# A change to a kernel

A Trainium2 kernel in Tile. Each change is traced through the code before it is run; then its result is given, and at the end why.

## The inputs

From the reference program:

~~~python
D_MODEL = 1024
BATCH = 1
SEQ = 512
DEPTH = 1
DEC_BATCH = 8
DEC_SEQ = 8
PAST_LEN = 1024
PAGE_SIZE = 128
CHUNK = 128
A_WIDTH = D_MODEL
A_GROUPS = 8
A_GDIM = A_WIDTH // A_GROUPS
N_HEADS = 16
HEAD_DIM = 64
N_KV_HEADS = 4
Q_PER_KV = N_HEADS // N_KV_HEADS
WINDOW = 128
N_BUCKETS = 32
MAX_DISTANCE = 128
D_FF = -(-8 * D_MODEL // (3 * 256)) * 256
DEEPNORM_ALPHA = (2 * DEPTH) ** 0.25
DEEPNORM_BETA = (8 * DEPTH) ** -0.25
LN_EPS = 1e-5
NEG_INF = -1e30
O_U = 0
O_V = O_U + A_WIDTH
O_Q = O_V + A_WIDTH
O_K = O_Q + N_HEADS * HEAD_DIM
O_VV = O_K + N_KV_HEADS * HEAD_DIM
O_G = O_VV + N_KV_HEADS * HEAD_DIM
IN_WIDTH = O_G + 2 * D_MODEL
kernel_name = "hybrid_gmlp_swa_sink_decoder_step"
_drawn_inputs = setup_inputs
def setup_inputs(seed: int = 0) -> dict:
    key = jax.random.key(seed)
    ks = jax.random.split(key, 24)
    f32 = jnp.float32
    nrm = lambda k, shp, sc: jax.random.normal(k, shp, f32) * sc
    return {
        "x_prompt": nrm(ks[0], (BATCH, SEQ, D_MODEL), 1.0),
        "x_sample": nrm(ks[1], (DEC_BATCH, DEC_SEQ, D_MODEL), 1.0),
        "cache_swa_k": nrm(ks[2], (DEPTH, DEC_BATCH, WINDOW, N_KV_HEADS, HEAD_DIM), 1.0),
        "cache_swa_v": nrm(ks[3], (DEPTH, DEC_BATCH, WINDOW, N_KV_HEADS, HEAD_DIM), 1.0),
        "rel_bias": nrm(ks[4], (N_BUCKETS, N_HEADS), 0.5),
        "w_in": nrm(ks[5], (DEPTH, D_MODEL, IN_WIDTH), D_MODEL ** -0.5),
        "ln_v_g": 1.0 + nrm(ks[6], (DEPTH, A_WIDTH), 0.05),
        "ln_v_b": nrm(ks[7], (DEPTH, A_WIDTH), 0.02),
        "w_s": nrm(ks[8], (DEPTH, A_GROUPS, CHUNK, CHUNK), CHUNK ** -0.5),
        "b_s": 1.0 + nrm(ks[9], (DEPTH, A_GROUPS, CHUNK), 0.1),
        "sinks": nrm(ks[10], (DEPTH, N_HEADS), 0.5),
        "w_pa": nrm(ks[11], (DEPTH, A_WIDTH, D_MODEL), A_WIDTH ** -0.5),
        "w_pb": nrm(ks[12], (DEPTH, N_HEADS * HEAD_DIM, D_MODEL), (N_HEADS * HEAD_DIM) ** -0.5),
        "w_o": nrm(ks[13], (DEPTH, D_MODEL, D_MODEL), DEEPNORM_BETA * D_MODEL ** -0.5),
        "ln1_g": 1.0 + nrm(ks[14], (DEPTH, D_MODEL), 0.05),
        "ln1_b": nrm(ks[15], (DEPTH, D_MODEL), 0.02),
        "w_gate": nrm(ks[16], (DEPTH, D_MODEL, D_FF), D_MODEL ** -0.5),
        "w_up": nrm(ks[17], (DEPTH, D_MODEL, D_FF), D_MODEL ** -0.5),
        "w_down": nrm(ks[18], (DEPTH, D_FF, D_MODEL), DEEPNORM_BETA * D_FF ** -0.5),
        "ln2_g": 1.0 + nrm(ks[19], (DEPTH, D_MODEL), 0.05),
        "ln2_b": nrm(ks[20], (DEPTH, D_MODEL), 0.02),
    }
def setup_inputs(seed=0):
    import zlib
    import numpy as np
    out = dict(_drawn_inputs(seed))
    spreads = {}
    factors = {'ln_v_b': 2.873,
     'b_s': 3.162,
     'sinks': 27.002,
     'ln1_b': 2.772,
     'ln2_b': 2.951,
     'rel_bias': 3.268}
    for name, (base, spread) in spreads.items():
        noise = np.random.default_rng([zlib.crc32(name.encode()), seed]).standard_normal(out[name].shape)
        drawn = base * np.exp(spread * noise) if base else spread * noise
        out[name] = __import__('jax').numpy.asarray(drawn.astype(out[name].dtype))
    for name, factor in factors.items():
        out[name] = (out[name] * factor).astype(out[name].dtype)
    return out
~~~

## The kernel

This version passes the check below. Parts that the changes do not touch are left out, as marked.

~~~python
import math
from contextlib import ExitStack
import numpy as np
import concourse.bacc as bacc
import concourse.bass as bass
import concourse.tile as tile
from concourse import mybir
from concourse.bass_utils import run_bass_kernel_spmd
F32 = mybir.dt.float32
F32R = mybir.dt.float32r
I32 = mybir.dt.int32
AF = mybir.ActivationFunctionType
ALU = mybir.AluOpType
AX = mybir.AxisListType
P = 128
D = 1024
KC = D // P
NP = 512
NS = 64
NT = NP + NS
HB = NT // 2
NB = NP // P
H = 16
HD = 64
G = 4
DB = 8
DS = 8
W = 128
SK = W + DS
DFF = 2816
FC = DFF // P
ALPHA = 2.0 ** 0.25
EPS = 1e-5
NEG = -1e30
NBKT = 32
NBIAS = W + DS * SK
def _bucket(n):
    n = np.maximum(np.asarray(n, np.int32), 0)
    half = NBKT // 2
    nf = np.maximum(n, 1).astype(np.float32)
    large = half + (
        np.log(nf / np.float32(half)) / np.float32(math.log(128 / half)) * np.float32(NBKT - half)
    ).astype(np.int32)
    return np.where(n < half, n, np.minimum(large, NBKT - 1))
def _bias_selector():
    sel = np.zeros((NBKT + 1, NBIAS), np.float32)
    i = np.arange(W)
    sel[_bucket(-i % W), i] = 1.0
    t = np.arange(DS)[:, None]
    j = np.arange(SK)[None, :]
    dist = (t + W - j).reshape(-1)
    ok = (dist >= 0) & (dist < W)
    col = W + np.arange(DS * SK)
    sel[_bucket(dist)[ok], col[ok]] = 1.0
    sel[NBKT, col[~ok]] = NEG
    return sel
FILLS = [tuple(x) for x in "q3 u0 k1 q4 q5 u1 q6 q7 u2 u3 u4 u5 u6 u7 g0 g1".split()]
FILLS = [(k, int(c)) for k, c in FILLS]
HALVES = ((0, 0, HB), (1, HB, NT))
EARLY = ((0, 0, 2 * P), (1, 2 * P, NT))
class Builder:
    def __init__(self, ctx, tc, I, O):
        self.tc, self.nc, self.I, self.O = tc, tc.nc, I, O
        pool = lambda name, bufs, **k: ctx.enter_context(tc.tile_pool(name=name, bufs=bufs, **k))
        self.pk = pool("pk", 1)
        self.px = pool("px", 1)
        self.pc = pool("pc", 22)
        self.pr = pool("pr", 5)
        self.ps_ = pool("psg", 2)
        self.praw = pool("praw", 3)
        self.phi = pool("phi", 4)
        self.plo = pool("plo", 4)
        self.pst = pool("pst", 4)
        self.pd = pool("pd", 1, space=bass.MemoryType.DRAM)
        self.unit_no, self.raws, self.pieces = 0, [], []
    def C(self, shape, dt, name):
        return self.pc.tile([P] + shape, dt, tag="c", name=name)
    def R(self, shape, dt, name):
        return self.pr.tile([P] + shape, dt, tag="r", name=name)
    def SG(self, name):
        return self.ps_.tile([P, NT], F32, tag="sg", name=name)
    def PS(self, name):
        return self.pp.tile([P, 2, 512], F32, tag="ps", name=name)
    def bank(self, name):
        return self.pb.tile([P, 512], F32, tag="b", name=name)
    def ST(self, n, name):
        return self.pst.tile([P, n], F32, tag=name, name=name)
    def split(self, hi, lo, src):
        self.nc.scalar.copy(out=hi, in_=src)
        return self.nc.vector.tensor_tensor(out=lo, in0=src, in1=hi.bitcast(F32), op=ALU.subtract)
    def fetch(self, n, parts=1):
        while len(self.raws) <= min(n, self.I["wall"].shape[0] - 1):
            i = len(self.raws)
            raw = self.praw.tile([P, 1024], F32, tag="raw", name=f"raw{i}")
            for w in range(parts):
                s = slice(w * 1024 // parts, (w + 1) * 1024 // parts)
                self.nc.sync.dma_start(out=raw[:, s], in_=self.I["wall"][i][:, s])
            self.raws.append(raw)
    def convert(self, n, parts=1, roomy=()):
        while len(self.pieces) <= min(n, self.I["wall"].shape[0] - 1):
            i = len(self.pieces)
            self.fetch(i + 2)
            if i in roomy:
                hi, lo = (self.C([1024], F32R, f"{x}{i}") for x in ("hi", "lo"))
            else:
                hi = self.phi.tile([P, 1024], F32R, tag="hi", name=f"hi{i}")
                lo = self.plo.tile([P, 1024], F32R, tag="lo", name=f"lo{i}")
            for w in range(parts):
                s = slice(w * 1024 // parts, (w + 1) * 1024 // parts)
                self.last_split = self.split(hi[:, s], lo[:, s], self.raws[i][:, s])
            self.pieces.append((hi, lo))
    def unit(self, a, parts=1, ahead=1):
        n = self.unit_no
        self.unit_no += 1
        self.convert(n + ahead, parts)
        f = lambda t: t.rearrange("p (a b) -> p a b", a=a)
        return tuple(f(t) for t in self.pieces[n])
    def mm(self, out, l, r, start, stop):
        self.last_mm = self.nc.tensor.matmul(out, l, r, start=start, stop=stop)
    def fm(self, ps, u, act, blocks=HALVES, ks=range(KC)):
        wh, wl = u
        for k in ks:
            xh, xl = act(k)
            for w, xs in ((wh, (xh, xl)), (wl, (xh,))):
                for b, t0, t1 in blocks:
                    for i, x in enumerate(xs):
                        self.mm(
                            ps[:, b, : t1 - t0], w[:, k, :], x[:, t0:t1],
                            k == 0 and w is wh and i == 0, k == KC - 1 and w is wl,
                        )
    def tm(self, out, act, wh, wl, t, first, last):
        xh, xl, xs = act
        if t < NB:
            s = slice(t * P, (t + 1) * P)
            self.mm(out, xh[:, s], wh, first, False)
            self.mm(out, xh[:, s], wl, False, False)
            self.mm(out, xl[:, s], wh, False, last)
        else:
            self.mm(out, xs, wh, first, False)
            self.mm(out, xs, wl, False, last)
    def rstd(self, mv, r, n):
        self.nc.gpsimd.tensor_scalar_add(r[:n], mv[:n, 1:2], EPS)
        self.nc.gpsimd.tensor_tensor(out=r[:n], in0=r[:n], in1=self.mhalf[:n], op=ALU.pow)
    def stats(self, st, z, n, half):
        if half == 0:
            st = self.pst.tile([P, 12], F32, tag="lnst", name="lnst", bufs=6)
        self.nc.vector.bn_stats(
            out=st[:n, 6 * half : 6 * half + 6], in_=z[:n, 512 * half : 512 * half + 512])
        return st
    def layer_norm(self, st, z, n, g, b):
        nc = self.nc
        mv = self.ST(2, "lnmv")
        r = self.ST(1, "lnr")
        nc.vector.bn_aggr(out=mv[:n], in_=st[:n].rearrange("p (a b) -> p a b", a=2))
        self.rstd(mv, r, n)
        nc.vector.scalar_tensor_tensor(
            out=z[:n], in0=z[:n], scalar=mv[:n, 0:1], in1=g[:n], op0=ALU.subtract, op1=ALU.mult)
        nc.vector.scalar_tensor_tensor(
            out=z[:n], in0=z[:n], scalar=r[:n], in1=b[:n], op0=ALU.mult, op1=ALU.add)
    def bcast(self, dst, src):
        self.nc.sync.dma_start(out=dst, in_=src.to_broadcast([P, src.shape[-1]]))
    def build(self):
        psum = lambda name, bufs: self.tc.tile_pool(
            name=name, bufs=bufs, space=bass.MemoryType.PSUM, reuse_waits="tile")
        with psum("pp0", 3) as self.pp, psum("pb0", 2) as self.pb:
            self.constants()
            self.projections_and_attention()
        with psum("pp", 4) as self.pp:
            self.sample_first()
            self.gmlp()
            self.merge()
            self.output_projection()
            self.ffn()
        with psum("pb", 8) as self.pb:
            self.ffn_down()
    def constants(self):
        nc = self.nc
        self.ident = self.pk.tile([P, P], F32, name="ident")
        ones = self.SG("ones")
        nc.gpsimd.memset(ones[:, :P], 1.0)
        nc.vector.memset(ones[:, P : P + 1], 1.0)
        nc.scalar.copy(out=ones[:, P + 1 : P + 2], in_=ones[:, P : P + 1])
        nc.gpsimd.affine_select(
            out=self.ident[:], in_=ones[:, :P], pattern=[[1, P]], compare_op=ALU.is_equal,
            fill=0.0, base=0, channel_multiplier=-1)
        self.mhalf = self.pk.tile([P, 1], F32, name="mhalf")
        nc.gpsimd.memset(self.mhalf[:], -0.5)
    def warm_up(self):
        z = self.C([512], mybir.dt.bfloat16, "zero")
        self.nc.vector.memset(z[:], 0.0)
        ps = self.bank("warm")
        for _ in range(10):
            self.mm(ps, z[:, :P], z[:], True, True)
    def load_x(self):
        nc, xT = self.nc, self.I["xT"]
        r = [self.C([2, NT], F32, f"xraw{i}") for i in range(4)]
        self.xraw = [r[k // 2][:, k % 2] for k in range(KC)]
        nc.sync.dma_start(out=r[0][:, 0], in_=xT[:, 0])
        self.fetch(0, parts=2)
        nc.sync.dma_start(out=r[0][:, 1], in_=xT[:, 1])
        self.bias_lookup()
        nc.sync.dma_start(out=r[1][:], in_=xT[:, 2:4])
        self.fetch(1)
        nc.sync.dma_start(out=r[2][:], in_=xT[:, 4:6])
        nc.sync.dma_start(out=r[3][:], in_=xT[:, 6:8])
        self.fetch(2)
    def xact(self, k):
        return self.X[:, k, :NT], self.X[:, k, NT:]
    def bias_lookup(self):
        nc = self.nc
        n1 = NBKT + 1
        self.rb = rb = self.pk.tile([P, H], F32, name="rb")
        self.bout = []
        self.sel = sel = [self.C([w], F32, f"bsel{w}") for w in (512, NBIAS - 512)]
        nc.gpsimd.memset(rb[:n1], 1.0)
        nc.sync.dma_start(out=rb[:NBKT], in_=self.I["rel_bias"])
        nc.sync.dma_start(out=sel[0][:n1], in_=self.I["bias_sel"][:, :512])
    def bias_products(self, part):
        nc = self.nc
        n1 = NBKT + 1
        sel = self.sel[part]
        w = sel.shape[1]
        out = self.C([w], F32, f"bout{part}")
        self.bout.append(out)
        for c in range(0, w, 512):
            o = self.bank(f"bias{part}_{c}")[:H, : min(512, w - c)]
            self.mm(o, self.rb[:n1], sel[:n1, c : min(c + 512, w)], True, True)
            nc.vector.tensor_copy(out=out[:H, c : min(c + 512, w)], in_=o)
    def bias_tables(self):
        nc = self.nc
        cd = self.pd.tile([H, W, W], F32, name="circ")
        out0 = self.bout[0]
        nc.sync.dma_start(out=cd, in_=out0[:H, :W].unsqueeze(1).to_broadcast([H, W, W]))
        self.Bsel = [self.C([8, P], F32, f"Bsel{i}") for i in range(2)]
        for i in range(2):
            src = bass.AP(cd.tensor, cd.offset + 8 * i * W * W, [[W - 1, P], [W * W, 8], [1, P]])
            nc.sync.dma_start(out=self.Bsel[i][:], in_=src)
    def sample_bias(self):
        nc = self.nc
        sd = self.pd.tile([H, DS * SK], F32, name="samp")
        out0, out1 = self.bout
        self.bias_s = self.misc[:, 768:904]
        nc.sync.dma_start(out=sd[:, : 512 - W], in_=out0[:H, W:])
        nc.sync.dma_start(out=sd[:, 512 - W :], in_=out1[:H])
        nc.sync.dma_start(out=self.bias_s, in_=sd.rearrange("h (t j) -> (h t) j", t=DS))
    def evac_k(self, ps, c):
        nc = self.nc
        self.kt += [self.C([2, NT], F32R, f"kt{2 * c + i}") for i in range(2)]
        for i in range(2):
            t = self.kt[2 * c + i]
            s = slice(64 * i, 64 * i + 64)
            f = lambda a: a.rearrange("p (b c) -> p b c", b=2)
            hi = f(t[s, 0])
            for o in range(2):
                oo = slice(64 * o, 64 * o + 64)
                nc.scalar.copy(out=f(t[oo, 0]), in_=ps[s, :, :HB])
            for o in range(2):
                oo = slice(64 * o, 64 * o + 64)
                nc.vector.tensor_tensor(
                    out=f(t[oo, 1]), in0=ps[s, :, :HB], in1=hi.bitcast(F32), op=ALU.subtract)
        nc.scalar.copy(out=self.kraw[:, c, :], in_=ps[:, 1, HB - 192 : HB])
    def evac_q(self, ps, c):
        nc = self.nc
        t = self.C([2, NT], F32R, f"qs{c}")
        self.qs[c] = t
        f = lambda a: a.rearrange("p (b c) -> p b c", b=2)
        for i in range(2):
            s = slice(64 * i, 64 * i + 64)
            o = slice(64 - 64 * i, 128 - 64 * i)
            nc.scalar.activation(out=f(t[s, i]), in_=ps[s, :, :HB], func=AF.Copy, scale=HD ** -0.5)
            nc.vector.scalar_tensor_tensor(
                out=f(t[o, i]), in0=ps[s, :, :HB], scalar=HD ** -0.5, in1=f(t[s, i]).bitcast(F32),
# ... lines 273 to 308 left out
    def new_rows(self, name, rows):
        o = self.O[name]
        for b in range(DB):
            self.nc.sync.dma_start(out=o[b, W - DS :], in_=rows[DS * b : DS * b + DS])
    def key_outputs(self):
        nc = self.nc
        kout = self.SG("kout")
        ps = self.PS("pskout")
        for c in range(2):
            nc.tensor.transpose(ps[:, 0, P * c : P * c + P], self.kraw[:, c, :P], self.ident[:])
            nc.tensor.transpose(ps[:NS, 0, 256 + P * c : 256 + P * c + P], self.kraw[:, c, P:], self.ident[:])
        nc.scalar.copy(out=kout[:, :256], in_=ps[:, 0, :256])
        nc.scalar.copy(out=kout[:NS, 256:512], in_=ps[:NS, 0, 256:512])
        nc.sync.dma_start(out=self.O["swa_k_prompt"], in_=kout[:, :256])
        self.new_rows("swa_k_sample", kout[:, 256:512])
# ... lines 324 to 349 left out
        sg = self.sinks[:, 4 * g : 4 * g + 4]
# ... lines 351 to 362 left out
    def attention_turn(self, g, n, pr):
# ... lines 364 to 368 left out
        pt = self.R([2, 512], F32R, f"pt{g}_{n}")
# ... lines 370 to 372 left out
        pc = self.R([2, 512], F32R, f"pc{g}_{n}")
# ... lines 374 to 379 left out
        return [(pc, n), (pt, n - 1)]
    def attention_values(self, g, n, parts):
        nc = self.nc
        po = self.bank(f"po{g}_{n}")
# ... lines 384 to 388 left out
        nc.scalar.copy(out=bot[:HD, :512], in_=po[HD:])
# ... lines 390 to 410 left out
    def sample_scores(self, kc):
        nc = self.nc
        S = self.C([DB, SK], F32, "samS")
# ... lines 414 to 445 left out
        ps = self.PS("pst")
# ... lines 447 to 476 left out
    def projections_and_attention(self):
        nc = self.nc
        self.X = self.px.tile([P, KC, 2 * NT], F32R, tag="x", name="X")
# ... lines 480 to 488 left out
        tiles = [self.PS(f"ps0_{c}") for c in range(2)]
# ... lines 490 to 519 left out
        for i, (g, n) in enumerate(blocks):
# ... lines 521 to 530 left out
            elif i + 1 < len(blocks):
                S = self.sample_scores(kc)
# ... lines 533 to 540 left out
    def sample_first(self):
        S, vc = self.sample
        turned = self.sample_turn(S)
        self.sample_rest = lambda: self.sample_values(vc, *turned)
    def run(self, gen):
        for _ in gen:
            pass
    def column_tile(self, kind, c):
        ps = self.PS(f"ps{kind}{c}")
        u = self.unit(KC)
        self.fm(ps, u, self.xact, ks=range(7))
        yield
        self.fm(ps, u, self.xact, ks=range(7, KC))
# ... lines 554 to 587 left out
    def gate(self, ps, j):
        if j % 2 == 0:
            self.T.append(self.C([2, NT], F32, f"T{j}"))
        return self.nc.scalar.activation(
            out=self.T[j // 2][:, j % 2].rearrange("p (b c) -> p b c", b=2), in_=ps[:, :, :HB],
            func=AF.Sigmoid)
    def gmlp(self):
        nc = self.nc
        lng = self.C([D], F32, "lnvg")
        lnb = self.C([D], F32, "lnvb")
        self.bcast(lng[:], self.I["ln_v_g"])
        self.bcast(lnb[:], self.I["ln_v_b"])
        ws = self.C([8, P], F32, "ws")
        nc.sync.dma_start(out=ws[:], in_=self.I["wsT"])
        nc.gpsimd.affine_select(
            out=ws[:], in_=ws[:], pattern=[[0, 8], [1, P]], compare_op=ALU.is_ge, fill=0.0, base=0,
            channel_multiplier=-1)
        bs = self.C([8, P], F32, "bs")
        self.bcast(bs.rearrange("p g t -> p (g t)"), self.I["b_s"])
        wd = self.C([8, NS], F32, "wd")
        nc.gpsimd.memset(wd[:NS], 0.0)
        for b in range(DB):
            nc.sync.dma_start(
                out=wd[DS * b : DS * b + DS, :, DS * b : DS * b + DS], in_=self.I["wsT"][:DS, :, :DS])
        nc.gpsimd.affine_select(
            out=wd[:NS], in_=wd[:NS], pattern=[[0, 8], [1, NS]], compare_op=ALU.is_ge, fill=0.0, base=0,
            channel_multiplier=-1)
        v = [self.R([D], F32, f"v{t}") for t in range(NB + 1)]
        st = [None] * (NB + 1)
        for half in range(2):
            s = slice(512 * half, 512 * half + 512)
            acc = self.accumulators(f"v{half}")
            for n in range(4):
                wh, wl = self.unit(2)
                for t in range(NB + 1):
                    for i in range(2):
                        k = 2 * n + i
                        self.tm(acc[t], (*self.xact(k), self.XS[:, k, :]), wh[:, i], wl[:, i], t, k == 0, k == KC - 1)
                if n == 0 and half == 0:
                    self.sample_rest()
            for t in range(NB):
                nc.scalar.activation(out=v[t][:, s], in_=acc[t], func=AF.Gelu_apprx_tanh)
                st[t] = self.stats(st[t], v[t], P, half)
            low = self.SG(f"vlow{half}")
            nc.scalar.copy(out=low[:NS, :512], in_=acc[NB][NS:])
            nc.vector.tensor_tensor(out=low[:NS, :512], in0=acc[NB][:NS], in1=low[:NS, :512], op=ALU.add)
            nc.scalar.activation(out=v[NB][:NS, s], in_=low[:NS, :512], func=AF.Gelu_apprx_tanh)
            st[NB] = self.stats(st[NB], v[NB], NS, half)
        with self.tc.issue_after(self.turned.ins):
            for t in self.u:
                nc.scalar.activation(out=t[:], in_=t[:], func=AF.Gelu_apprx_tanh)
        for t in range(NB + 1):
            n = P if t < NB else NS
            self.layer_norm(st[t], v[t], n, lng, lnb)
        nc.sync.dma_start(out=self.O["gmlp_v_sample"], in_=v[NB][:NS])
        self.v, self.ws, self.wd, self.bs = v, ws, wd, bs
    def accumulators(self, name):
        t = [self.PS(f"acc_{name}_{i}") for i in range(3)]
        return [t[i // 2][:, i % 2, :] for i in range(NB + 1)]
    def spatial_gate(self, g):
        nc = self.nc
        cs = slice(P * g, P * g + P)
        ps = self.PS(f"sgu{g}")
        for c in range(NB):
            self.mm(ps[:, 0, P * c : P * c + P], self.v[c][:, cs], self.ws[:, g], True, True)
        self.mm(ps[:, 1, :NS], self.v[NB][:NS, cs], self.wd[:NS, g], True, True)
        y = self.SG(f"ya{g}")
        f = lambda a: a.rearrange("p (c t) -> p c t", c=NB)
        nc.vector.tensor_tensor(
            out=f(y[:, :NP]), in0=f(ps[:, 0]), in1=self.bs[:, g].unsqueeze(1).to_broadcast([P, NB, P]),
            op=ALU.add)
        f = lambda a: a.rearrange("p (b t) -> p b t", b=DB)
        nc.vector.tensor_tensor(
            out=f(y[:, NP:]), in0=f(ps[:, 1, :NS]),
            in1=self.bs[:, g, :DS].unsqueeze(1).to_broadcast([P, DB, DS]), op=ALU.add)
        nc.vector.tensor_tensor(out=y[:], in0=y[:], in1=self.u[g // 2][:, g % 2], op=ALU.mult)
        t = self.C([2, NT], F32R, f"yA{g}")
        self.split(t[:, 0], t[:, 1], y[:])
        return t
    def merge(self):
        nc = self.nc
        half = lambda a: a.rearrange("p (b c) -> p b c", b=2)
        def gate(j, name, sg):
            ps = self.PS(f"ps{name}{j}")
            self.fm(ps, self.unit(KC), self.xact)
            return nc.scalar.activation(out=half(sg), in_=ps[:, :, :HB], func=AF.Sigmoid)
        def product(j, name, y):
            ps = self.PS(f"ps{name}{j}")
            self.fm(ps, self.unit(KC), lambda k: (y[k][:, 0], y[k][:, 1]))
            return ps
        yA = []
        for t in self.T:
            nc.scalar.activation(out=t[:], in_=t[:], func=AF.Sigmoid)
        for j in range(2, 8):
            ps = self.PS(f"psga{j}")
            self.fm(ps, self.unit(KC), self.xact)
            copied = self.gate(ps, j)
            if j == 2:
                self.key_outputs()
            for g in range(len(yA), min(8, max(0, 3 * j - 10))):
                yA.append(self.spatial_gate(g))
        T = [t[:, i] for t in self.T for i in range(2)]
        for j in range(8):
            ps = product(j, "pa", yA)
            with self.tc.issue_after(self.last_split.ins):
                nc.vector.tensor_tensor(out=half(T[j]), in0=ps[:, :, :HB], in1=half(T[j]), op=ALU.mult)
        with self.tc.issue_after(copied.ins):
            for n, src in (("swa_k_sample", "cache_k"), ("swa_v_sample", "cache_v")):
                nc.scalar.dma_start(out=self.O[n][:, : W - DS], in_=self.I[src][:, DS:])
        yB = []
        for j in range(8):
            t = self.C([2, NT], F32R, f"yBs{j}")
            self.split(t[:, 0], t[:, 1], self.yB[j // 2][:, j % 2])
            yB.append(t)
        self.m = []
        for j in range(8):
            sg = self.SG(f"gb{j}")
            gate(j, "gb", sg[:])
            ps = product(j, "pb", yB)
            nc.vector.tensor_tensor(out=half(sg[:]), in0=ps[:, :, :HB], in1=half(sg[:]), op=ALU.mult)
            nc.gpsimd.tensor_tensor(out=sg[:], in0=sg[:], in1=T[j], op=ALU.add)
            self.m.append(self.stacked(sg, f"m{j}"))
    def stacked(self, src, name):
        nc = self.nc
        t = self.C([2 * NT], F32R, name)
        nc.scalar.copy(out=t[:, :NT], in_=src[:])
        nc.vector.tensor_tensor(
            out=t[:, NT + NS :], in0=src[:, :NP], in1=t[:, :NP].bitcast(F32), op=ALU.subtract)
        nc.vector.tensor_tensor(
            out=t[:, NT : NT + NS], in0=src[:, NP:], in1=t[:, NP:NT].bitcast(F32), op=ALU.subtract)
        return t
    def tmact(self, t):
        return t[:, :NP], t[:, NT + NS :], t[:, NP : NP + 2 * NS]
    def residual(self, t, z, acc, s):
        nc = self.nc
        if t < NB:
            nc.vector.scalar_tensor_tensor(
                out=z[:, s], in0=z[:, s], scalar=ALPHA, in1=acc, op0=ALU.mult, op1=ALU.add)
        else:
            low = self.SG("low")
            nc.scalar.copy(out=low[:NS, :512], in_=acc[NS:])
            nc.vector.scalar_tensor_tensor(
                out=z[:NS, s], in0=z[:NS, s], scalar=ALPHA, in1=low[:NS, :512], op0=ALU.mult, op1=ALU.add)
            nc.vector.tensor_tensor(out=z[:NS, s], in0=z[:NS, s], in1=acc[:NS], op=ALU.add)
    def output_projection(self):
        nc = self.nc
        lng = self.C([D], F32, "ln1g")
        lnb = self.C([D], F32, "ln1b")
        self.bcast(lng[:], self.I["ln1_g"])
        self.bcast(lnb[:], self.I["ln1_b"])
        z = [self.R([D], F32, f"z{t}") for t in range(NB + 1)]
        for t in range(NB + 1):
            n = P if t < NB else NS
            nc.sync.dma_start(out=z[t][:n], in_=self.I["xtok"][t * P : t * P + n])
        self.x1T = self.px.tile([P, KC, 2 * NT], F32R, tag="x", name="x1T")
        acc = self.accumulators("o0")
        for n in range(4):
            wh, wl = self.unit(2, ahead=int(n < 3))
            for t in range(NB + 1):
                for i in range(2):
                    k = 2 * n + i
                    self.tm(acc[t], self.tmact(self.m[k]), wh[:, i], wl[:, i], t, k == 0, k == KC - 1)
        st = [None] * (NB + 1)
        rows = [P] * NB + [NS]
        for t in range(NB + 1):
            self.residual(t, z[t], acc[t], slice(0, 512))
            st[t] = self.stats(None, z[t], rows[t], 0)
        n = self.unit_no
        self.convert(n + 6, roomy=range(n, n + 4))
        us = [self.unit(2) for _ in range(4)]
        def turn(t, pt=None):
            n = rows[t]
            if pt is None:
                pt = self.PS(f"x1t{t}")
                pt = pt[:, 0], pt[:, 1]
            for k in range(KC):
                nc.tensor.transpose(
                    pt[k // 4][:, n * (k % 4) : n * (k % 4) + n], z[t][:n, P * k : P * k + P], self.ident[:n, :n])
            for c in range(2):
                src = pt[c][:, : 4 * n].rearrange("p (k t) -> p k t", k=4)
                hi = self.x1T[:, 4 * c : 4 * c + 4, t * P : t * P + n]
                lo = self.x1T[:, 4 * c : 4 * c + 4, NT + t * P : NT + t * P + n]
                self.split(hi, lo, src)
        order = (0, 1, 2, NB, 3)
        for i, t in enumerate(order):
            ps = self.PS(f"acc_o1_{t}")
            for k in range(KC):
                wh, wl = us[k // 2]
                self.tm(ps[:, 0], self.tmact(self.m[k]), wh[:, k % 2], wl[:, k % 2], t, k == 0, k == KC - 1)
            self.residual(t, z[t], ps[:, 0], slice(512, 1024))
            self.stats(st[t], z[t], rows[t], 1)
            self.layer_norm(st[t], z[t], rows[t], lng, lnb)
            if i in (2, 3):
                turn(order[i - 2])
        self.turn = turn
        self.x1 = z
    def ffn(self):
        nc = self.nc
        half = lambda a: a.rearrange("p (b c) -> p b c", b=2)
        act = lambda k: (self.x1T[:, k, :NT], self.x1T[:, k, NT:])
        self.h = []
        def finish(j, pg, pu):
            sg = self.SG(f"silu{j}")
            nc.scalar.activation(out=half(sg[:]), in_=pg[:, :, :HB], func=AF.Silu)
            nc.vector.tensor_tensor(out=half(sg[:]), in0=pu[:, :, :HB], in1=half(sg[:]), op=ALU.mult)
            self.h.append(self.stacked(sg, f"h{j}"))
        us = [self.unit(KC, ahead=0) for _ in range(4)]
        ps = [self.PS(f"ffn0_{i}") for i in range(4)]
        spare = [p[:, 1] for p in ps]
        turns = [(2, (spare[0], spare[3])), (NB, (spare[1][:, :256], spare[1][:, 256:])),
                 (3, (spare[0], spare[2]))]
        for i in range(4):
            self.fm(ps[i], us[i], act, blocks=EARLY[:1])
            if i < 3:
                self.turn(*turns[i])
        for i in range(4):
            self.fm(ps[i], us[i], act, blocks=EARLY[1:])
            if i % 2:
                sg = self.SG(f"silu{i // 2}")
                for b, t0, t1 in EARLY:
                    s = slice(t0, t1)
                    nc.scalar.activation(out=sg[:, s], in_=ps[i - 1][:, b, : t1 - t0], func=AF.Silu)
                    nc.vector.tensor_tensor(
                        out=sg[:, s], in0=ps[i][:, b, : t1 - t0], in1=sg[:, s], op=ALU.mult)
                self.h.append(self.stacked(sg, f"h{i // 2}"))
        for j in range(2, FC):
            pg = self.PS(f"psg{j}")
            self.fm(pg, self.unit(KC), act)
            pu = self.PS(f"psup{j}")
            self.fm(pu, self.unit(KC), act)
            finish(j, pg, pu)
    def ffn_down(self):
        nc = self.nc
        lng = self.px.tile([P, 2, D], F32, tag="x", name="ln2")
        self.bcast(lng[:, 0], self.I["ln2_g"])
        self.bcast(lng[:, 1], self.I["ln2_b"])
        nu = FC // 2
        banks = lambda name, n: [self.bank(f"{name}_{i}") for i in range(n)]
        acc = banks("d0", NB + 1)
        for n in range(nu):
            wh, wl = self.unit(2)
            for t in range(NB + 1):
                for i in range(2):
                    k = 2 * n + i
                    self.tm(acc[t], self.tmact(self.h[k]), wh[:, i], wl[:, i], t, k == 0, k == FC - 1)
        st = [None] * (NB + 1)
        rows = [P] * NB + [NS]
        for t in range(NB + 1):
            self.residual(t, self.x1[t], acc[t], slice(0, 512))
            st[t] = self.stats(None, self.x1[t], rows[t], 0)
        *acc, spare = banks("d1", NB + 2)
        t3 = [acc[NB - 1][:, :256], spare[:, :256]]
        last = 4
        for n in range(nu - last):
            wh, wl = self.unit(2)
            for t in range(NB + 1):
                for i in range(2):
                    k = 2 * n + i
                    act = self.tmact(self.h[k])
                    if t != NB - 1:
                        self.tm(acc[t], act, wh[:, i], wl[:, i], t, k == 0, False)
                        continue
                    for j in range(2):
                        c = slice(256 * j, 256 * j + 256)
                        self.tm(t3[j], act, wh[:, i, c], wl[:, i, c], t, k == 0, False)
        us = [self.unit(2) for _ in range(last)]
        def rest(t, out, c):
            for k in range(2 * (nu - last), FC):
                wh, wl = us[k // 2 - (nu - last)]
                self.tm(out, self.tmact(self.h[k]), wh[:, k % 2, c], wl[:, k % 2, c], t,
                        False, k == FC - 1)
        for t in (NB, 0, 1, 2):
            rest(t, acc[t], slice(0, 512))
            self.residual(t, self.x1[t], acc[t], slice(512, 1024))
            n = rows[t]
            self.stats(st[t], self.x1[t], n, 1)
            self.layer_norm(st[t], self.x1[t], n, lng[:, 0], lng[:, 1])
            dst = self.O["y_prompt"][t * P : t * P + n] if t < NB else self.O["y_sample"]
            nc.sync.dma_start(out=dst, in_=self.x1[t][:n])
        t, z = NB - 1, self.x1[NB - 1]
        s3 = self.pk.tile([P, 18], F32, name="lnst3")
        nc.vector.tensor_copy(out=s3[:, :6], in_=st[t][:, :6])
        for i in range(2):
            c = slice(256 * i, 256 * i + 256)
            rest(t, t3[i], c)
            zc = slice(512 + 256 * i, 768 + 256 * i)
            self.residual(t, z, t3[i], zc)
            nc.vector.bn_stats(out=s3[:, 6 * i + 6 : 6 * i + 12], in_=z[:, zc])
        self.last_norm(s3, z, lng[:, 0], lng[:, 1], self.O["y_prompt"][t * P :])
    def last_norm(self, st, z, g, b, dst):
# ... lines 878 to 882 left out
        self.rstd(mv, r, P)
        for c, queue in ((slice(0, 416), nc.scalar), (slice(416, 832), nc.sync)):
            nc.vector.scalar_tensor_tensor(
                out=z[:, c], in0=z[:, c], scalar=mv[:, 0:1], in1=g[:, c], op0=ALU.subtract, op1=ALU.mult)
            nc.vector.scalar_tensor_tensor(
                out=z[:, c], in0=z[:, c], scalar=r[:], in1=b[:, c], op0=ALU.mult, op1=ALU.add)
            sent = queue.dma_start(out=dst[:, c], in_=z[:, c])
        c = slice(832, D)
        nc.gpsimd.tensor_scalar(
            out=q[:], in0=mv[:, 0:1], scalar1=r[:], scalar2=-1.0, op0=ALU.mult, op1=ALU.mult)
        nc.scalar.activation(out=z[:, c], in_=z[:, c], func=AF.Identity, bias=q[:], scale=r[:])
        nc.gpsimd.tensor_tensor(out=z[:, c], in0=z[:, c], in1=g[:, c], op=ALU.mult)
        nc.gpsimd.tensor_tensor(out=z[:, c], in0=z[:, c], in1=b[:, c], op=ALU.add)
        with self.tc.issue_after(sent.ins):
            nc.sync.dma_start(out=dst[:, c], in_=z[:, c])
def _weights(w_in, w_pa, w_pb, w_o, w_gate, w_up, w_down):
    units = []
    def fm(w):
        units.append(w.reshape(KC, P, P).transpose(1, 0, 2).reshape(P, 1024))
    def tm(w):
        n = w.shape[1]
        a = 1024 // n
        w = w.reshape(-1, a, P, n).transpose(0, 2, 1, 3)
        units.extend(w.reshape(-1, P, 1024))
    o_v, o_q, o_k, o_av, o_g = 1024, 2048, 3072, 3328, 3584
    col = lambda o, c: w_in[:, o + P * c : o + P * c + P]
    tm(np.concatenate([col(o_k, 0), col(o_q, 0)], 1))
    fm(col(o_q, 1))
    tm(w_in[:, o_av:o_g])
    fm(col(o_q, 2))
    start = {"q": o_q, "k": o_k, "u": 0, "g": o_g}
    for kind, c in FILLS:
        fm(col(start[kind], c))
    for i in range(2):
        tm(w_in[:, o_v + 512 * i : o_v + 512 * i + 512])
    for j in range(2, 8):
        fm(col(o_g, j))
    for j in range(8):
        fm(w_pa[:, P * j : P * j + P])
    for j in range(8):
        fm(col(o_g + D, j))
        fm(w_pb[:, P * j : P * j + P])
    for i in range(2):
        tm(w_o[:, 512 * i : 512 * i + 512])
    for j in range(FC):
        fm(w_gate[:, P * j : P * j + P])
        fm(w_up[:, P * j : P * j + P])
    for i in range(2):
        tm(w_down[:, 512 * i : 512 * i + 512])
    return np.stack(units)
_OUTS = {
    "y_prompt": ((NP, D), (1, NP, D)),
    "y_sample": ((NS, D), (DB, DS, D)),
    "swa_k_prompt": ((W, G * HD), (1, 1, W, G, HD)),
    "swa_v_prompt": ((W, G * HD), (1, 1, W, G, HD)),
    "swa_k_sample": ((DB, W, G * HD), (1, DB, W, G, HD)),
    "swa_v_sample": ((DB, W, G * HD), (1, DB, W, G, HD)),
    "gmlp_v_sample": ((NS, D), (1, DB, DS, D)),
}
def layouts(x_prompt, x_sample, cache_swa_k, cache_swa_v, rel_bias, w_in, ln_v_g, ln_v_b, w_s, b_s, sinks,
            w_pa, w_pb, w_o, ln1_g, ln1_b, w_gate, w_up, w_down, ln2_g, ln2_b):
    x = np.concatenate([x_prompt.reshape(NP, D), x_sample.reshape(NS, D)], 0)
    ck = cache_swa_k[0]
    a = {
        "xT": x.T.reshape(KC, P, NT).transpose(1, 0, 2),
        "xtok": x,
        "wall": _weights(w_in[0], w_pa[0], w_pb[0], w_o[0], w_gate[0], w_up[0], w_down[0]),
        "kcT": ck.reshape(2, 4, W, G, HD).transpose(0, 4, 1, 3, 2).reshape(P, 4, G, W),
        "vcT": cache_swa_v[0].reshape(DB, W, G * HD).transpose(1, 0, 2),
        "cache_k": ck.reshape(DB, W, G * HD),
        "cache_v": cache_swa_v[0].reshape(DB, W, G * HD),
        "rel_bias": rel_bias,
        "bias_sel": _bias_selector(),
        "wsT": w_s[0].transpose(2, 0, 1),
        "b_s": b_s[0].reshape(1, 8 * P),
        "sinks": sinks[0].reshape(1, H),
        "sinks_p": np.repeat(sinks[0], DS).reshape(P, 1),
    }
    for n, v in (("ln_v_g", ln_v_g), ("ln_v_b", ln_v_b), ("ln1_g", ln1_g), ("ln1_b", ln1_b),
                 ("ln2_g", ln2_g), ("ln2_b", ln2_b)):
        a[n] = v[0].reshape(1, D)
    return {k: np.ascontiguousarray(v) for k, v in a.items()}
def program(arrays):
    nc = bacc.Bacc("TRN2", target_bir_lowering=False, num_devices=1)
    I = {
        n: nc.dram_tensor(f"in_{n}_dram", v.shape, mybir.dt.from_np(v.dtype), kind="ExternalInput").ap()
        for n, v in arrays.items()
    }
    O = {
        n: nc.dram_tensor(f"out_{n}_dram", s, F32, kind="ExternalOutput").ap()
        for n, (s, _) in _OUTS.items()
    }
    with tile.TileContext(nc) as tc, ExitStack() as ctx:
        Builder(ctx, tc, I, O).build()
    return nc
def kernel(**inputs):
    arrays = layouts(**{k: np.asarray(v) for k, v in inputs.items()})
    nc = program(arrays)
    r = run_bass_kernel_spmd(nc, [{f"in_{n}_dram": v for n, v in arrays.items()}], core_ids=[0])
    return tuple(r.results[0][f"out_{n}_dram"].reshape(s) for n, (_, s) in _OUTS.items())
~~~

## The check

Each version is built for the chip and then run in the instruction-level simulator with its race detector on. The run must end, and the outputs must be finite and agree with the reference within bounds. A version can fail by a data race, a semaphore race, a deadlock, NaN or inf, wrong values, a read of memory that it has not written, or a refusal by the build. The simulator fills memory that was never written with NaN and refuses most reads of bytes that still belong to an earlier tile. Tile gives a tile its slot at its first write; tiles of one tag take their slots in the order in which the code first writes them, while other ready work may be reordered; a deadlock over slots is found when the kernel is built.

## Change 1, to the kernel above

~~~diff
--- before.py
+++ after.py
@@ -66,7 +66,8 @@
         self.px = pool("px", 1)
         self.pc = pool("pc", 22)
         self.pr = pool("pr", 5)
-        self.ps_ = pool("psg", 2)
+        self.ps_ = pool("psg", 4)
+        self.pt = pool("pt", 2)
         self.praw = pool("praw", 3)
         self.phi = pool("phi", 4)
         self.plo = pool("plo", 4)
@@ -115,6 +116,45 @@
         self.convert(n + ahead, parts)
         f = lambda t: t.rearrange("p (a b) -> p a b", a=a)
         return tuple(f(t) for t in self.pieces[n])
+    def weight_group(self):
+        nc = self.nc
+        n = self.unit_no
+        self.unit_no += 2
+        self.fetch(n + 2)
+        q = lambda t, i: t[:, 512 * i : 512 * i + 512]
+        a, b = self.raws[n], self.raws[n + 1]
+        self.pieces += [None, None]
+        t = self.pt.tile([P, 1536], F32, tag="t", name=f"t{n}")
+        ops = {}
+        def parts(src, *names):
+            w = 512 * len(names)
+            k = len(ops)
+            hi = self.phi.tile([P, 1024], F32R, tag="hi", name=f"ghi{n}_{k}")
+            lo = self.plo.tile([P, 1024], F32R, tag="lo", name=f"glo{n}_{k}")
+            self.last_split = self.split(hi[:, :w], lo[:, :w], src[:, :w])
+            for i, x in enumerate(names):
+                ops[x] = tuple(q(y, i).rearrange("p (c m) -> p c m", c=4) for y in (hi, lo))
+        sub = lambda e, out, x, y: e.tensor_tensor(out=out, in0=x, in1=y, op=ALU.subtract)
+        sub(nc.vector, q(t, 0), q(b, 0), q(a, 1))
+        sub(nc.vector, q(a, 1), q(a, 1), q(a, 0))
+        sub(nc.gpsimd, q(t, 1), q(b, 0), q(a, 1))
+        yield ops
+        parts(a, "B11", "T1")
+        yield ops
+        sub(nc.gpsimd, q(t, 2), q(b, 1), q(t, 1))
+        parts(t, "T3", "T2")
+        yield ops
+        parts(b, "B22", "B21")
+        yield ops
+        parts(t[:, 1024:], "T4")
+        yield ops
+    def product(self, out, w, act, first, last):
+        wh, wl = w
+        for c in range(4):
+            xh, xl = act(c)
+            self.mm(out, wh[:, c], xh, first and c == 0, False)
+            self.mm(out, wh[:, c], xl, False, False)
+            self.mm(out, wl[:, c], xh, False, last and c == 3)
     def mm(self, out, l, r, start, stop):
         self.last_mm = self.nc.tensor.matmul(out, l, r, start=start, stop=stop)
     def fm(self, ps, u, act, blocks=HALVES, ks=range(KC)):
@@ -125,7 +165,7 @@
                 for b, t0, t1 in blocks:
                     for i, x in enumerate(xs):
                         self.mm(
-                            ps[:, b, : t1 - t0], w[:, k, :], x[:, t0:t1],
+                            (ps[b] if isinstance(ps, list) else ps[:, b])[:, : t1 - t0], w[:, k, :], x[:, t0:t1],
                             k == 0 and w is wh and i == 0, k == KC - 1 and w is wl,
                         )
     def tm(self, out, act, wh, wl, t, first, last):
@@ -170,8 +210,8 @@
             self.gmlp()
             self.merge()
             self.output_projection()
+        with psum("pb", 8) as self.pb:
             self.ffn()
-        with psum("pb", 8) as self.pb:
             self.ffn_down()
     def constants(self):
         nc = self.nc
@@ -740,6 +780,7 @@
             n = P if t < NB else NS
             nc.sync.dma_start(out=z[t][:n], in_=self.I["xtok"][t * P : t * P + n])
         self.x1T = self.px.tile([P, KC, 2 * NT], F32R, tag="x", name="x1T")
+        self.x1raw = [[self.C([4 * HB], F32, f"x1raw{a}{c}") for c in range(2)] for a in range(2)]
         acc = self.accumulators("o0")
         for n in range(4):
             wh, wl = self.unit(2, ahead=int(n < 3))
@@ -765,6 +806,12 @@
                     pt[k // 4][:, n * (k % 4) : n * (k % 4) + n], z[t][:n, P * k : P * k + P], self.ident[:n, :n])
             for c in range(2):
                 src = pt[c][:, : 4 * n].rearrange("p (k t) -> p k t", k=4)
+                for a in range(2):
+                    t0, t1 = max(t * P, a * HB), min(t * P + n, a * HB + HB)
+                    if t0 < t1:
+                        nc.scalar.copy(
+                            out=self.x1raw[a][c].rearrange("p (k t) -> p k t", k=4)[:, :, t0 - a * HB : t1 - a * HB],
+                            in_=src[:, :, t0 - t * P : t1 - t * P])
                 hi = self.x1T[:, 4 * c : 4 * c + 4, t * P : t * P + n]
                 lo = self.x1T[:, 4 * c : 4 * c + 4, NT + t * P : NT + t * P + n]
                 self.split(hi, lo, src)
@@ -783,17 +830,13 @@
         self.x1 = z
     def ffn(self):
         nc = self.nc
-        half = lambda a: a.rearrange("p (b c) -> p b c", b=2)
-        act = lambda k: (self.x1T[:, k, :NT], self.x1T[:, k, NT:])
+        x1T = self.x1T
+        act = lambda k: (x1T[:, k, :NT], x1T[:, k, NT:])
         self.h = []
-        def finish(j, pg, pu):
-            sg = self.SG(f"silu{j}")
-            nc.scalar.activation(out=half(sg[:]), in_=pg[:, :, :HB], func=AF.Silu)
-            nc.vector.tensor_tensor(out=half(sg[:]), in0=pu[:, :, :HB], in1=half(sg[:]), op=ALU.mult)
-            self.h.append(self.stacked(sg, f"h{j}"))
+        self.hraw = [self.C([2, NT], F32, "hraw0")]
         us = [self.unit(KC, ahead=0) for _ in range(4)]
-        ps = [self.PS(f"ffn0_{i}") for i in range(4)]
-        spare = [p[:, 1] for p in ps]
+        ps = [[self.bank(f"ffn0_{i}_{b}") for b in range(2)] for i in range(4)]
+        spare = [p[1] for p in ps]
         turns = [(2, (spare[0], spare[3])), (NB, (spare[1][:, :256], spare[1][:, 256:])),
                  (3, (spare[0], spare[2]))]
         for i in range(4):
@@ -806,16 +849,81 @@
                 sg = self.SG(f"silu{i // 2}")
                 for b, t0, t1 in EARLY:
                     s = slice(t0, t1)
-                    nc.scalar.activation(out=sg[:, s], in_=ps[i - 1][:, b, : t1 - t0], func=AF.Silu)
+                    nc.scalar.activation(out=sg[:, s], in_=ps[i - 1][b][:, : t1 - t0], func=AF.Silu)
                     nc.vector.tensor_tensor(
-                        out=sg[:, s], in0=ps[i][:, b, : t1 - t0], in1=sg[:, s], op=ALU.mult)
-                self.h.append(self.stacked(sg, f"h{i // 2}"))
+                        out=self.hraw[0][:, i // 2, s], in0=ps[i][b][:, : t1 - t0], in1=sg[:, s], op=ALU.mult)
+        S = self.combinations()
+        h = lambda c: (x1T[:, c, :HB], x1T[:, c, NT : NT + HB])
+        left = {
+            "B11": lambda c: (x1T[:, c, :HB], x1T[:, c, NT : NT + HB]),
+            "B21": lambda c: (x1T[:, 4 + c, :HB], x1T[:, 4 + c, NT : NT + HB]),
+            "T4": lambda c: (x1T[:, 4 + c, HB:NT], x1T[:, 4 + c, NT + HB :]),
+        }
+        for x, (hi, lo) in zip(("T1", "T2", "T3", "B22"), S):
+            left[x] = lambda c, hi=hi, lo=lo: (hi[:, c], lo[:, c])
+        nxt = self.weight_group()
+        for _ in nxt:
+            pass
+        ops = _
         for j in range(2, FC):
-            pg = self.PS(f"psg{j}")
-            self.fm(pg, self.unit(KC), act)
-            pu = self.PS(f"psup{j}")
-            self.fm(pu, self.unit(KC), act)
-            finish(j, pg, pu)
+            w = ops
+            prep = self.weight_group() if j + 1 < FC else iter(())
+            ops = self.ffn_group(j, w, left, prep)
+            if j >= FC - 2:
+                self.stack_h(3)
+    def combinations(self):
+        nc = self.nc
+        (a11, a12), (a21, a22) = self.x1raw
+        tt = lambda e, out, x, y, op: e.tensor_tensor(out=out, in0=x, in1=y, op=op)
+        tt(nc.vector, a22, a21, a22, ALU.add)
+        tt(nc.gpsimd, a21, a11, a21, ALU.subtract)
+        tt(nc.vector, a11, a22, a11, ALU.subtract)
+        tt(nc.vector, a12, a12, a11, ALU.subtract)
+        out = []
+        for i, src in ((0, a22), (1, a11), (3, a12), (2, a21)):
+            hi, lo = (self.C([4, HB], F32R, f"S{i}{x}") for x in "hl")
+            f = lambda t: t.rearrange("p c t -> p (c t)")
+            self.split(f(hi), f(lo), src)
+            out.append((i, (hi, lo)))
+        return [x for _, x in sorted(out, key=lambda o: o[0])]
+    def ffn_group(self, j, w, left, prep):
+        nc = self.nc
+        x, y, z = (self.bank(f"{n}{j}")[:, :HB] for n in "xyz")
+        g, u = self.SG(f"g{j}"), self.SG(f"u{j}")
+        lo, hi = slice(0, HB), slice(HB, NT)
+        ops = None
+        step = lambda: next(prep, None)
+        go = lambda out, n, first, last: self.product(out, w[n], left[n], first, last)
+        add = lambda t, s, ps: nc.vector.tensor_tensor(out=t[:, s], in0=ps, in1=t[:, s], op=ALU.add)
+        silu = lambda s, src: nc.scalar.activation(out=g[:, s], in_=src, func=AF.Silu)
+        go(x, "B11", True, True)
+        nc.scalar.copy(out=g[:, lo], in_=x)
+        go(z, "T1", True, True)
+        nc.scalar.copy(out=u[:, hi], in_=z)
+        ops = step()
+        go(x, "T2", False, True)
+        nc.scalar.copy(out=u[:, lo], in_=x)
+        step()
+        go(z, "B22", False, True)
+        add(u, lo, z)
+        go(x, "T3", False, True)
+        add(u, hi, x)
+        step()
+        go(y, "B21", True, True)
+        add(g, lo, y)
+        silu(lo, g[:, lo])
+        step()
+        go(x, "T4", False, True)
+        silu(hi, x)
+        step()
+        if j % 2 == 0:
+            self.hraw.append(self.C([2, NT], F32, f"hraw{j}"))
+        nc.vector.tensor_tensor(out=self.hraw[-1][:, j % 2], in0=u[:], in1=g[:], op=ALU.mult)
+        return ops
+    def stack_h(self, n):
+        while len(self.h) < min(n, FC):
+            j = len(self.h)
+            self.h.append(self.stacked(self.hraw[j // 2][:, j % 2], f"h{j}"))
     def ffn_down(self):
         nc = self.nc
         lng = self.px.tile([P, 2, D], F32, tag="x", name="ln2")
@@ -826,6 +934,7 @@
         acc = banks("d0", NB + 1)
         for n in range(nu):
             wh, wl = self.unit(2)
+            self.stack_h(2 * n + 6)
             for t in range(NB + 1):
                 for i in range(2):
                     k = 2 * n + i
@@ -899,6 +1008,10 @@
     units = []
     def fm(w):
         units.append(w.reshape(KC, P, P).transpose(1, 0, 2).reshape(P, 1024))
+    def pair(w1, w2):
+        b = [w.reshape(2, KC // 2, P, P).transpose(0, 2, 1, 3).reshape(2, P, 512) for w in (w1, w2)]
+        units.append(np.concatenate([b[0][0], b[1][0]], 1))
+        units.append(np.concatenate([b[1][1], b[0][1]], 1))
     def tm(w):
         n = w.shape[1]
         a = 1024 // n
@@ -925,8 +1038,12 @@
     for i in range(2):
         tm(w_o[:, 512 * i : 512 * i + 512])
     for j in range(FC):
-        fm(w_gate[:, P * j : P * j + P])
-        fm(w_up[:, P * j : P * j + P])
+        g, u = (w[:, P * j : P * j + P] for w in (w_gate, w_up))
+        if j < 2:
+            fm(g)
+            fm(u)
+        else:
+            pair(g, u)
     for i in range(2):
         tm(w_down[:, 512 * i : 512 * i + 512])
     return np.stack(units)
@@ -963,7 +1080,7 @@
         a[n] = v[0].reshape(1, D)
     return {k: np.ascontiguousarray(v) for k, v in a.items()}
 def program(arrays):
-    nc = bacc.Bacc("TRN2", target_bir_lowering=False, num_devices=1)
+    nc = bacc.Bacc("TRN2", target_bir_lowering=False, num_devices=1, dynamic_dma_scratch_size=1024)
     I = {
         n: nc.dram_tensor(f"in_{n}_dram", v.shape, mybir.dt.from_np(v.dtype), kind="ExternalInput").ap()
         for n, v in arrays.items()
~~~

### Trace

1. The hunks in order.
- Pools: `psg` goes from 2 to 4 slots; new `pt` has 2 slots of [P,1536] fp32.
- `weight_group` and `product` are new: they touch `raws`, tags `t`, `hi`, `lo`, with subtractions on VectorE and GpSimd.
- `fm` accepts a list of banks.
- `ffn` moves under `psum("pb", 8)`.
- Four `x1raw` tiles [P,1152] fp32, tag `c`.
- `turn` adds ScalarE copies from PSUM into `x1raw`.
- `ffn`: eight banks, `hraw`, `combinations` (eight S tiles, tag `c`), `ffn_group` (banks x, y, z; g and u in tag `sg`), `stack_h`.
- `ffn_down` calls `stack_h(2 * n + 6)`.
- `pair` changes the weight layout for j ≥ 2.
- `dynamic_dma_scratch_size=1024`.

2. SBUF space, bytes per partition. `px` 8×1152×4 = 36,864. `pc` 22×4,608 = 101,376. `pr` 5×4,096 = 20,480. `psg` 4×2,304 = 9,216. `pt` 2×6,144 = 12,288. `praw` 12,288. `phi` plus `plo` 32,768. The sum is 225,280. Printed `pk` tiles add 512+4+64+72, and `pst` adds 288+32+16 before padding, about 226,270 in all. The Trainium skill, SBUF — State Buffer, gives 224 KiB = 229,376 active; less 1,024 of scratch leaves 228,352. About 2,080 bytes remain for padding and for allocations in lines left out. The previous total was 16,896 smaller against a limit of about 208 KiB, so the margin shrinks by 16,896 − 15,360 = 1,536 bytes: the printed margin was about 3,600. Whether it fits cannot be formed from printed lines; a refusal for space stays possible.

3. Does the algebra hold? With a = [g0|u0] and b = [u1|g1]: B11=g0, B12=u0, B22=u1, B21=g1. q(t,0)=B22−B12=T3; q(a,1)=B12−B11=T1; q(t,1)=B22−T1=T2; q(t,2)=B21−T2=T4. In `combinations`: S0=A21+A22, S1=S0−A11, S2=A11−A21, S3=A12−S1, paired with T1, T2, T3, B22. x=P1, gate low=P1+A12·B21. z=S0·T1 goes to u high. x adds S1·T2 (U2) into u low; z adds S3·B22, so u low = U2+P5+P3. x adds S2·T3 (U3); u high = U3+P5; gate high = U3+A22·T4. With T4 negated against the Winograd form this gives C21 = U3−P4. `left["B21"]` is `x1T[:, 4 + c, :HB]`=A12 and `left["T4"]` is A22. The values are right on paper.

4. PSUM bits. x, y, z each own a bank and open with `start=True`; later groups use `first=False` onto bits that nothing clears. Reads between groups are ordered by Tile. Three banks per group rotate over eight slots. `turn(0)` and `turn(1)` run inside `output_projection`, and the later turns receive `spare`, so `self.PS` is not called after `pp` closes.

5. `x1raw` coverage. t=2 spans 256..384: a=0 takes 256..288, a=1 takes 288..384. t=4 spans 512..576 into a=1 columns 224..288. All 288 columns of each tile are written before `combinations`.

6. Units and raws. `convert(n + 6, ...)` fills pieces n..n+6, four `unit(2)` use n..n+3, `ffn` takes n+4..n+7 with `ahead=0`. So `len(pieces)` equals `unit_no` when `weight_group` appends its two `None`. Three raw slots: a, b and the fetched n+2; raw n+3 needs a, released after `parts(a, ...)`, traced earlier. Closed.

7. Slots `hi`/`lo`, 4 each; a group takes four. Group j+1's first piece needs the slot holding B11, T1 of group j. `step()` 1 runs only the subtractions; step 2, after T2, splits a', with B11 and T1 consumed. Step 3, after T3, splits t' with T3, T2 consumed. Step 4, after B21, splits b'. Step 5, after T4, splits T4'. Every reuse follows the last reader. `ops` is the same dict, complete by then. For j=21 `prep` is empty and `convert` in `ffn_down` follows.

8. Tag `c`, 22 slots, during the groups. At `combinations`: 4 `x1raw`, `hraw0`, 8 S = 13; `m`, `ln1g`, `ln1b` and the roomy pieces have had their last readers in `output_projection` and `turn` inputs. In `output_projection` itself: 8 `m` + 2 + 8 roomy = 18, plus `x1raw[0][0..1]` at turns 0 and 1 = 20, and a=1 arrives at turn 2: 22 at most. It fits. During groups: 8 S plus hraw0, hraw2, …, hraw20 = 11, so 19. At j=20 `stack_h(3)` adds h0, h1, h2: 22, and hraw0 is released after h1: 21. j=21 allocates nothing.

9. Tag `c` in `ffn_down`. After group 21 the S tiles go: live are 10 hraw and 3 h = 13. Every h stays live through the d1 pass, as the d1 loop reads `self.h[k]` again for all k. n=0 stacks h3..h5: h3 14, hraw2 freed 13, h4 14, h5 15, hraw4 freed 14. Each later n adds two h and frees one hraw: after n the count is 14+n, with a peak of 15+n while the odd h is written. n=7 stacks h18, h19: before 20, h18 21, h19 22, hraw18 freed 21. n=8 stacks h20, h21: h20 makes 22 (h0..h20 = 21, plus the tile `hraw20`). h21 needs a 23rd slot: its first write `nc.scalar.copy(out=t[:, :NT], in_=src[:])` reads `hraw[10][:, 1]`, so that tile cannot be released before the write.

10. Can any h be released first? h0..h19 are read in d0 and in d1. d1 opens `banks("d1", NB + 2)`: six banks while d0's five are held until `residual`, which needs k=21, hence h21. Three of eight banks are free. d1's writes at k=0,1 run t=0,1,2, then t3[0]: the fourth bank. acc[0..2] get the free slots, acc[3] waits for a d0 bank. h0 is read for all t, so it is released only after d1's t=3 and t=4 matmuls, which wait on d0's release, which waits on h21. h14..h21 are read later still, in `rest`. So h21 waits for a slot held by h0..h20 or hraw20, and each of these waits on h21. The old code formed h21 from an `sg` tile, using exactly 22 slots; the source now sits in tag `c`, making 23. The cycle holds on every schedule.

11. Remaining places. GpSimd operands are all SBUF; the chain q(t,1) then q(t,2) stays on the same partitions and Tile orders it. `add` reads one PSUM input only. Tag `sg` holds g, u of two groups in 4 slots.

12. Weighing. The slot cycle on tag `c` at `h21` is certain from the printed lines and is found at build time. A space refusal in step 2 is only possible, though it could come earlier. The forecast is a deadlock reported by the build.

Verdict before the run: it deadlocks (chance of passing: 4 in 100).

### Result

The version deadlocked.

~~~text
DeadlockException: Deadlock detected!
Tile h21_8237 (needed by I-8238, InstTensorCopy from kernel.py::753) is waiting for a slot of tag 'c' of pool 'pc' (bufs=22); all of that tag's slots are held by h0_7761, h10_8023, h11_8027, h12_8065, h13_8069, h14_8107, h15_8111, h16_8149, h17_8153, h18_8191, h19_8195, h1_7765, h20_8233, h2_7769, h3_7893, h4_7897, h5_7901, h6_7939, h7_7943, h8_7981, h9_7985, hraw20_7759.
Tile hi126_8443 (needed by I-8445, InstTensorCopy from kernel.py::90) is waiting for a slot of tag 'hi' of pool 'phi' (bufs=4); all of that tag's slots are held by hi122_8271, hi123_8305, hi124_8363, hi125_8403.
Tile raw129_8481 (needed by I-8482, InstDMACopy from kernel.py::98) is waiting for a slot of tag 'raw' of pool 'praw' (bufs=3); all of that tag's slots are held by raw126_8361, raw127_8401, raw128_8441.
Tile d1_3_8358 (needed by I-8385, InstMatmult from kernel.py::159) is waiting for a slot of tag 'b' of pool 'pb' (bufs=8); all of that tag's slots are held by d0_0_7874, d0_1_7875, d0_2_7876, d0_3_7877, d0_4_7878, d1_0_8355, d1_1_8356, d1_2_8357.
If the tiles on a line above must be live at the same time, raise bufs= for their tag or give some of them another tag.
  line 1097, in kernel: nc = program(arrays)
  line 1092, in program: with tile.TileContext(nc) as tc, ExitStack() as ctx:
~~~

## Trying a fix

Steps 9 and 10 found this: `h21` waits in tag `c` while h0 to h20 and `hraw20` hold all 22 slots. `d1_3`, `hi126` and `raw129` queue behind it. The repair moves only `hraw20` to tag `t`, idle after the last weight group and large enough.

~~~diff
--- before.py
+++ after.py
@@ -918,5 +918,9 @@
         step()
         if j % 2 == 0:
-            self.hraw.append(self.C([2, NT], F32, f"hraw{j}"))
+            if j < FC - 2:
+                raw = self.C([2, NT], F32, f"hraw{j}")
+            else:
+                raw = self.pt.tile([P, 2, NT], F32, tag="t", name=f"hraw{j}")
+            self.hraw.append(raw)
         nc.vector.tensor_tensor(out=self.hraw[-1][:, j % 2], in0=u[:], in1=g[:], op=ALU.mult)
         return ops
~~~

Before h20, tag `c` now holds 20 tiles, h0 to h19, so h20 and h21 make exactly 22. `hraw20` needs 4,608 of a 6,144-byte slot, so no space is added. Its first write follows that of the last weight group's `t`, whose readers do not depend on it, and no later tile wants tag `t`. The remaining risk is the tight space total of step 2, or a numerical or simulator fault that the deadlock hid. Chance of passing: 82 in 100.

The patched version stopped with an error in the simulator.

~~~text
RuntimeError: I-5453: start=False matmul into x2_5414 outside an open accumulation group in that PSUM bank (none started, already stopped, or the data belongs to another group): missing start=True?
~~~

### A second try, on top of the first

The deadlock is gone: the schedule was built and the simulator reached the first weight group, so a second fault that the first hid now shows. `x2_5414` is bank x of j=2. `go(x, "B11", True, True)` ends with stop=True. `go(x, "T2", False, True)` then begins with start=False, so it adds to a closed group, as the message says. The same slip stands at `T3` and `T4` on x and at `B22` on z; step 4 let them pass. Every product needs its own opened and closed group, and the sums that the bank carried over must come from SBUF. Keeping one group open would instead have ScalarE and VectorE read unfinished groups. With P6 and P7 the products of T2 and T3, g's upper half can hold P1+P6, then take P7 and T4's product.

~~~diff
--- before.py
+++ after.py
@@ -902,11 +902,13 @@
         nc.scalar.copy(out=u[:, hi], in_=z)
         ops = step()
-        go(x, "T2", False, True)
-        nc.scalar.copy(out=u[:, lo], in_=x)
+        go(x, "T2", True, True)
+        nc.vector.tensor_tensor(out=g[:, hi], in0=x, in1=g[:, lo], op=ALU.add)
+        add(u, hi, g[:, hi])
         step()
-        go(z, "B22", False, True)
-        add(u, lo, z)
-        go(x, "T3", False, True)
+        go(z, "B22", True, True)
+        nc.vector.tensor_tensor(out=u[:, lo], in0=z, in1=u[:, hi], op=ALU.add)
+        go(x, "T3", True, True)
         add(u, hi, x)
+        add(g, hi, x)
         step()
         go(y, "B21", True, True)
@@ -914,6 +916,7 @@
         silu(lo, g[:, lo])
         step()
-        go(x, "T4", False, True)
-        silu(hi, x)
+        go(x, "T4", True, True)
+        add(g, hi, x)
+        silu(hi, g[:, hi])
         step()
         if j % 2 == 0:
~~~

Each of the seven products now starts and stops its own group. u's upper half becomes P1+P6+P5; adding z gives u low, and adding P7 gives u high. g's upper half becomes P1+P6+P7 plus T4's product, as before. No tile or bank is added, each VectorE instruction reads at most one PSUM input, and the order of weight readers is unchanged. What could remain is a fault later in the run, such as values outside the bounds. Chance of passing: 85 in 100.

The patched version passed the check.

The run confirms both repairs in the simulator; the patched version was not run on a chip. The slot cycle is cured. The second patch cures the group fault for the check and keeps seven products, but gives up accumulation across them in PSUM: one ScalarE copy becomes four more VectorE instructions per group. "Every product needs its own opened and closed group" is false on the chip, and so is the claim that the carried sums must come from SBUF: by the Trainium skill's PSUM page the hardware allows a synchronised read in the middle of a group.

## Why change 1 failed

Slots: tiles that must be live together cannot exceed `bufs` of their tag, as the deadlock message implies. Before the change `stacked(sg, ...)` read its source from tag `sg`, so the 22 `h` tiles had tag `c` to themselves.

Groups: by the simulator's message, a matmul with start=False, issued as `mm` issues it here, needs a group that is still open in its bank. `go(x, "T2", False, True)` came after a product that had already stopped. In the original kernel, chains such as the d1 pass of `ffn_down` pass stop only on their last matmul, so nothing was added to a closed group.

On trn2 the second rule is narrower. The Trainium skill's page PSUM — Partial Sum Buffer gives `last_mm` no observable effect: the bits stay set until the next `first_mm` matmul on that bank and quadrant. A later matmul without it would add as step 4 assumed. The check still objects, and the patch meets it by opening each product afresh.

On a chip. The build stops while the instructions are being ordered, so no program exists and nothing reaches a chip.

The trace in hindsight. Steps 9 and 10 decided it. Step 9 is loose in saying that the d1 loop reads `self.h[k]` for all k: that loop covers k=0 to 13 and `rest` covers k=14 to 21, as step 10 says, so the count stands. Step 2's margin rested on left-out allocations; its sum of 225,280 bytes recounts. The patched version has the same pool sizes and passed, which settles the space doubt.

The weight and activation combinations of step 3 and the coverage, units and weight slots of steps 5 to 7 are unchanged in the patched version, which agreed with the reference in the simulator. Step 4 follows the PSUM bits but not the simulator's group rule: once the slot cycle was gone, the run refused the `first=False` products that it had passed. The patched version no longer adds across products in PSUM, so its run does not confirm step 4 for the code as first written.

To carry over. When a change stages results in an extra tile of the same pool tag as the tiles built from it, count the live tiles of that tag at each first write, against `bufs`. At the last conversion these are all long-lived outputs plus the source tile still being read. When a matmul issued as `mm` issues it here continues a sum with start=False, the simulator also wants the group before it not to be stopped yet; on trn2 the written-bits decide whether it adds.
